# The opening phase: turning the prompt and sample rows, and splitting the PSUM copies between the scalar and vector engines

A Trainium2 kernel in raw Bass, reviewed for correctness before it was run.

## The reference

~~~python
import jax, jax.numpy as jnp
from jax import lax
import numpy as np
D_MODEL = 1024
BATCH = 1
SEQ = 512
DEPTH = 2
DEC_BATCH = 1
DEC_SEQ = 32
PAST_LEN = 256
CHUNK = 64
QBLK = 128
RBLK = 16
N_AB = (DEPTH + 1) // 2
N_CD = DEPTH // 2
A_HEADS = 4
A_DK = 128
A_DV = 128
B_HEADS = 4
B_DK = 64
B_DV = 128
B_GATE_RANK = 16
B_GATE_NORM = 16.0
C_HEADS = 8
C_HD = 64
D_HEADS = 8
D_KV_HEADS = 2
D_HD = 64
IDX_HEADS = 4
IDX_DIM = 64
IDX_TOPK_MAX = 256
IDX_SCALE = (IDX_DIM ** -0.5) * (IDX_HEADS ** -0.5)
FFN_HIDDEN = ((8 * D_MODEL // 3 + 255) // 256) * 256
AB_SIZES = (A_HEADS * A_DK, A_HEADS * A_DK, A_HEADS * A_DV, A_HEADS * A_DV,
            B_HEADS * B_DK, B_HEADS * B_DK, B_HEADS * B_DV, B_HEADS * B_DV, B_GATE_RANK)
AB_IN = sum(AB_SIZES)
AB_MIX = A_HEADS * A_DV + B_HEADS * B_DV
CD_SIZES = (C_HEADS * C_HD, C_HEADS * C_HD, C_HEADS * C_HD, C_HEADS,
            D_HEADS * D_HD, D_KV_HEADS * D_HD, D_KV_HEADS * D_HD, IDX_HEADS * IDX_DIM, IDX_DIM, IDX_HEADS)
CD_IN = sum(CD_SIZES)
CD_MIX = C_HEADS * C_HD + D_HEADS * D_HD
F32 = jnp.float32
kernel_name = "hybrid_stream_hgrn2_gla_fox_dsa"
def rmsnorm(x, g, eps=1e-6):
    xf = x.astype(F32)
    y = xf * lax.rsqrt(jnp.mean(xf * xf, axis=-1, keepdims=True) + eps) * g.astype(F32)
    return y.astype(x.dtype)
def split_cols(h, sizes):
    return jnp.split(h, [int(o) for o in np.cumsum(sizes)[:-1]], axis=-1)
def heads(z, n):
    return z.reshape(z.shape[:-1] + (n, z.shape[-1] // n))
def to_blocks(z, nb, blk):
    return z.reshape((z.shape[0], nb, blk) + z.shape[2:]).swapaxes(0, 1)
def from_blocks(z):
    return z.swapaxes(0, 1).reshape((z.shape[1], z.shape[0] * z.shape[2]) + z.shape[3:])
def gated_linear_recurrence(q, k, v, log_a, s0):
    t_len = q.shape[1]
    n_blk = -(-t_len // RBLK)
    pad = ((0, 0), (0, n_blk * RBLK - t_len), (0, 0), (0, 0))
    qb, kb, vb, ab = (to_blocks(jnp.pad(z.astype(F32), pad), n_blk, RBLK) for z in (q, k, v, log_a))
    causal = jnp.tril(jnp.ones((RBLK, RBLK), dtype=bool))
    def step(s, blk):
        qc, kc, vc, ac = blk
        b = jnp.cumsum(ac, axis=1)
        b_last = b[:, -1]
        q_dec = qc * jnp.exp(b)
        att = jnp.einsum('blhk,bmhk->bhlm', q_dec, kc * jnp.exp(-b))
        att = jnp.where(causal, att, 0.0)
        o = jnp.einsum('blhk,bhkv->blhv', q_dec, s) + jnp.einsum('bhlm,bmhv->blhv', att, vc)
        s_new = jnp.exp(b_last)[..., None] * s + jnp.einsum(
            'blhk,blhv->bhkv', kc * jnp.exp(b_last[:, None] - b), vc)
        return s_new, o
    s_final, o = lax.scan(step, s0.astype(F32), (qb, kb, vb, ab))
    return from_blocks(o)[:, :t_len], s_final
def ab_mixer(xn, w_in, w_out, lower_bound, a_gnorm, w_gk, b_gk, b_gnorm, s_a, s_b):
    bsz, t_len = xn.shape[:2]
    h = jnp.einsum('btd,de->bte', xn, w_in)
    a_q, a_f, a_i, a_g, b_q, b_k, b_v, b_g, b_lr = split_cols(h, AB_SIZES)
    f = lower_bound + (1.0 - lower_bound) * jax.nn.sigmoid(a_f.astype(F32))
    o_a, s_a_new = gated_linear_recurrence(
        heads(jax.nn.silu(a_q), A_HEADS), heads(1.0 - f, A_HEADS), heads(a_i, A_HEADS),
        heads(jnp.log(f), A_HEADS), s_a)
    o_a = rmsnorm(o_a, a_gnorm) * jax.nn.silu(heads(a_g, A_HEADS).astype(F32))
    gk = jnp.einsum('btr,rk->btk', b_lr, w_gk) + b_gk
    log_alpha = jax.nn.log_sigmoid(gk.astype(F32)) / B_GATE_NORM
    o_b, s_b_new = gated_linear_recurrence(
        heads(b_q * (B_DK ** -0.5), B_HEADS), heads(b_k, B_HEADS), heads(b_v, B_HEADS),
        heads(log_alpha, B_HEADS), s_b)
    o_b = rmsnorm(o_b, b_gnorm) * jax.nn.silu(heads(b_g, B_HEADS).astype(F32))
    o = jnp.concatenate([o_a.reshape(bsz, t_len, -1), o_b.reshape(bsz, t_len, -1)], axis=-1).astype(xn.dtype)
    return jnp.einsum('bte,ed->btd', o, w_out), s_a_new, s_b_new
def fox_attention(q, k_all, v_all, logf_all, q_start):
    bsz, tq, h, hd = q.shape
    s_len = k_all.shape[1]
    qblk = min(QBLK, tq)
    nb = tq // qblk
    cum = jnp.cumsum(logf_all.astype(F32), axis=1)
    cum_q = lax.slice_in_dim(cum, q_start, q_start + tq, axis=1)
    cum_t = cum.transpose(0, 2, 1)
    key_pos = jnp.arange(s_len)
    q_pos = q_start + jnp.arange(tq)
    def block(args):
        qb, cqb, pb = args
        logits = jnp.einsum('bqhd,bshd->bhqs', qb, k_all).astype(F32) * (hd ** -0.5)
        logits = logits + cqb.transpose(0, 2, 1)[..., None] - cum_t[:, :, None, :]
        logits = jnp.where(key_pos[None, None, None, :] <= pb[None, None, :, None], logits, -jnp.inf)
        p = jax.nn.softmax(logits, axis=-1)
        return jnp.einsum('bhqs,bshd->bqhd', p.astype(v_all.dtype), v_all)
    out = lax.map(block, (to_blocks(q, nb, qblk), to_blocks(cum_q, nb, qblk), q_pos.reshape(nb, qblk)))
    return from_blocks(out)
def dsa_attention(q, k_all, v_all, iq, iw, ik_all, q_start):
    bsz, tq, h, hd = q.shape
    s_len, g = k_all.shape[1], k_all.shape[2]
    topk = min(IDX_TOPK_MAX, s_len // 4)
    qblk = min(QBLK, tq)
    nb = tq // qblk
    key_chunk = jnp.arange(s_len) // CHUNK
    q_pos = q_start + jnp.arange(tq)
    gather_rows = jax.vmap(lambda rows, idx: rows[idx])
    def block(args):
        qb, iqb, iwb, pb = args
        q_chunk = pb // CHUNK
        score = jax.nn.relu(jnp.einsum('bqhd,bsd->bqhs', iqb, ik_all).astype(F32))
        score = jnp.einsum('bqhs,bqh->bqs', score, iwb.astype(F32)) * IDX_SCALE
        admissible = key_chunk[None, :] <= q_chunk[:, None]
        score = jnp.where(admissible[None], score, -jnp.inf)
        _, idx = lax.top_k(score, topk)
        valid = key_chunk[idx] <= q_chunk[None, :, None]
        k_sel = gather_rows(k_all, idx)
        v_sel = gather_rows(v_all, idx)
        qg = qb.reshape(bsz, qblk, g, h // g, hd)
        logits = jnp.einsum('bqgnd,bqkgd->bqgnk', qg, k_sel).astype(F32) * (hd ** -0.5)
        logits = jnp.where(valid[:, :, None, None, :], logits, -jnp.inf)
        p = jax.nn.softmax(logits, axis=-1)
        o = jnp.einsum('bqgnk,bqkgd->bqgnd', p.astype(v_sel.dtype), v_sel)
        return o.reshape(bsz, qblk, h, hd)
    out = lax.map(block, (to_blocks(q, nb, qblk), to_blocks(iq, nb, qblk), to_blocks(iw, nb, qblk),
                          q_pos.reshape(nb, qblk)))
    return from_blocks(out)
def cd_mixer(xn, w_in, f_bias, w_out, cache):
    bsz, t_len = xn.shape[:2]
    h = jnp.einsum('btd,de->bte', xn, w_in)
    c_q, c_k, c_v, c_f, d_q, d_k, d_v, d_iq, d_ik, d_iw = split_cols(h, CD_SIZES)
    c_q, c_k, c_v = heads(c_q, C_HEADS), heads(c_k, C_HEADS), heads(c_v, C_HEADS)
    c_logf = jax.nn.log_sigmoid(c_f.astype(F32) + f_bias.astype(F32))
    d_q, d_k, d_v = heads(d_q, D_HEADS), heads(d_k, D_KV_HEADS), heads(d_v, D_KV_HEADS)
    d_iq = heads(d_iq, IDX_HEADS)
    rows = (c_k, c_v, c_logf, d_k, d_v, d_ik)
    if cache is None:
        q_start, keys = 0, rows
    else:
        q_start = cache[0].shape[1]
        keys = [jnp.concatenate([c.astype(r.dtype), r], axis=1) for c, r in zip(cache, rows)]
    fk, fv, flogf, dk, dv, dik = keys
    o_c = fox_attention(c_q, fk, fv, flogf, q_start)
    o_d = dsa_attention(d_q, dk, dv, d_iq, d_iw, dik, q_start)
    o = jnp.concatenate([o_c.reshape(bsz, t_len, -1), o_d.reshape(bsz, t_len, -1)], axis=-1).astype(xn.dtype)
    return jnp.einsum('bte,ed->btd', o, w_out), rows
def swiglu(xn, w_in, w_out):
    gate, up = jnp.split(jnp.einsum('btd,df->btf', xn, w_in), 2, axis=-1)
    return jnp.einsum('btf,fd->btd', jax.nn.silu(gate) * up, w_out)
def run_trunk(x, hgrn_s, gla_s, cd_cache, norm_mix, norm_ffn, norm_final, ab_w_in, ab_w_out,
              hgrn_lb_logits, hgrn_gnorm, gla_w_gk, gla_b_gk, gla_gnorm, cd_w_in, cd_w_out,
              fox_f_bias, ffn_w_in, ffn_w_out):
    lbs = jnp.cumsum(jax.nn.softmax(hgrn_lb_logits.astype(F32), axis=0), axis=0)
    new_hgrn, new_gla, new_cd = [], [], []
    for layer in range(DEPTH):
        li = layer // 2
        xn = rmsnorm(x, norm_mix[layer])
        if layer % 2 == 0:
            y, sa, sb = ab_mixer(xn, ab_w_in[li], ab_w_out[li], lbs[li], hgrn_gnorm[li], gla_w_gk[li],
                                 gla_b_gk[li], gla_gnorm[li], hgrn_s[li], gla_s[li])
            new_hgrn.append(sa)
            new_gla.append(sb)
        else:
            cache = None if cd_cache is None else [c[li] for c in cd_cache]
            y, rows = cd_mixer(xn, cd_w_in[li], fox_f_bias[li], cd_w_out[li], cache)
            new_cd.append(rows)
        x = x + y
        x = x + swiglu(rmsnorm(x, norm_ffn[layer]), ffn_w_in[layer], ffn_w_out[layer])
    cd_rows = [jnp.stack([r[j] for r in new_cd]) for j in range(6)]
    return (rmsnorm(x, norm_final), jnp.stack(new_hgrn), jnp.stack(new_gla), *cd_rows)
def setup_inputs(seed: int = 0) -> dict:
    key = jax.random.key(seed)
    ks = iter(jax.random.split(key, 32))
    def nrm(shape, scale=1.0, offset=0.0):
        return offset + scale * jax.random.normal(next(ks), shape, dtype=F32)
    return {
        'x_prompt': nrm((BATCH, SEQ, D_MODEL)),
        'x_sample': nrm((DEC_BATCH, DEC_SEQ, D_MODEL)),
        'state_hgrn': nrm((N_AB, DEC_BATCH, A_HEADS, A_DK, A_DV), 0.5),
        'state_gla': nrm((N_AB, DEC_BATCH, B_HEADS, B_DK, B_DV), 1.0),
        'cache_fox_k': nrm((N_CD, DEC_BATCH, PAST_LEN, C_HEADS, C_HD)),
        'cache_fox_v': nrm((N_CD, DEC_BATCH, PAST_LEN, C_HEADS, C_HD)),
        'cache_fox_logf': jax.nn.log_sigmoid(nrm((N_CD, DEC_BATCH, PAST_LEN, C_HEADS), 0.5, 2.0)),
        'cache_dsa_k': nrm((N_CD, DEC_BATCH, PAST_LEN, D_KV_HEADS, D_HD)),
        'cache_dsa_v': nrm((N_CD, DEC_BATCH, PAST_LEN, D_KV_HEADS, D_HD)),
        'cache_dsa_ik': nrm((N_CD, DEC_BATCH, PAST_LEN, IDX_DIM)),
        'norm_mix': nrm((DEPTH, D_MODEL), 0.05, 1.0),
        'norm_ffn': nrm((DEPTH, D_MODEL), 0.05, 1.0),
        'norm_final': nrm((D_MODEL,), 0.05, 1.0),
        'ab_w_in': nrm((N_AB, D_MODEL, AB_IN), D_MODEL ** -0.5),
        'ab_w_out': nrm((N_AB, AB_MIX, D_MODEL), AB_MIX ** -0.5),
        'hgrn_lb_logits': nrm((N_AB + 1, A_HEADS * A_DK), 0.5),
        'hgrn_gnorm': nrm((N_AB, A_DV), 0.05, 1.0),
        'gla_w_gk': nrm((N_AB, B_GATE_RANK, B_HEADS * B_DK), B_GATE_RANK ** -0.5),
        'gla_b_gk': nrm((N_AB, B_HEADS * B_DK), 0.1),
        'gla_gnorm': nrm((N_AB, B_DV), 0.05, 1.0),
        'cd_w_in': nrm((N_CD, D_MODEL, CD_IN), D_MODEL ** -0.5),
        'cd_w_out': nrm((N_CD, CD_MIX, D_MODEL), CD_MIX ** -0.5),
        'fox_f_bias': nrm((N_CD, C_HEADS), 0.1, 2.0),
        'ffn_w_in': nrm((DEPTH, D_MODEL, 2 * FFN_HIDDEN), D_MODEL ** -0.5),
        'ffn_w_out': nrm((DEPTH, FFN_HIDDEN, D_MODEL), FFN_HIDDEN ** -0.5),
    }
def reference(x_prompt, x_sample, state_hgrn, state_gla, cache_fox_k, cache_fox_v, cache_fox_logf,
              cache_dsa_k, cache_dsa_v, cache_dsa_ik, norm_mix, norm_ffn, norm_final, ab_w_in, ab_w_out,
              hgrn_lb_logits, hgrn_gnorm, gla_w_gk, gla_b_gk, gla_gnorm, cd_w_in, cd_w_out, fox_f_bias,
              ffn_w_in, ffn_w_out):
    weights = (norm_mix, norm_ffn, norm_final, ab_w_in, ab_w_out, hgrn_lb_logits, hgrn_gnorm, gla_w_gk,
               gla_b_gk, gla_gnorm, cd_w_in, cd_w_out, fox_f_bias, ffn_w_in, ffn_w_out)
    bp = x_prompt.shape[0]
    zero_hgrn = jnp.zeros((N_AB, bp, A_HEADS, A_DK, A_DV), F32)
    zero_gla = jnp.zeros((N_AB, bp, B_HEADS, B_DK, B_DV), F32)
    (y_prompt, p_hgrn, p_gla, p_fox_k, p_fox_v, p_fox_logf, p_dsa_k, p_dsa_v, p_dsa_ik) = run_trunk(
        x_prompt, zero_hgrn, zero_gla, None, *weights)
    cd_cache = (cache_fox_k, cache_fox_v, cache_fox_logf, cache_dsa_k, cache_dsa_v, cache_dsa_ik)
    (y_sample, s_hgrn, s_gla, s_fox_k, s_fox_v, s_fox_logf, s_dsa_k, s_dsa_v, s_dsa_ik) = run_trunk(
        x_sample, state_hgrn, state_gla, cd_cache, *weights)
    return (y_prompt, y_sample, p_hgrn, p_gla, p_fox_k, p_fox_v, p_fox_logf, p_dsa_k, p_dsa_v, p_dsa_ik,
            s_hgrn, s_gla, s_fox_k, s_fox_v, s_fox_logf, s_dsa_k, s_dsa_v, s_dsa_ik)
_drawn_inputs = setup_inputs
def setup_inputs(seed=0):
    import zlib
    import numpy as np
    out = dict(_drawn_inputs(seed))
    spreads = {}
    factors = {}
    for name, (base, spread) in spreads.items():
        noise = np.random.default_rng([zlib.crc32(name.encode()), seed]).standard_normal(out[name].shape)
        drawn = base * np.exp(spread * noise) if base else spread * noise
        out[name] = __import__('jax').numpy.asarray(drawn.astype(out[name].dtype))
    for name, factor in factors.items():
        out[name] = (out[name] * factor).astype(out[name].dtype)
    return out
~~~

## The kernel before

This version passed the check below.

Parts that the change does not touch are left out, as marked.

~~~python
from contextlib import ExitStack
import concourse.bass as bass
from concourse import mybir
ALU = mybir.AluOpType
ACT = mybir.ActivationFunctionType
F32 = mybir.dt.float32
F32R = mybir.dt.float32r
BF16 = mybir.dt.bfloat16
U32 = mybir.dt.uint32
AX_X = mybir.AxisListType.X
P = 128
SLOTS = 4
LEAD = 2
class Chain:
    def __init__(self, eng, sem):
        self.eng, self.sem, self.n = eng, sem, 0
    def add(self, ins):
        ins.then_inc(self.sem, 1)
        self.n = self.n + 1
        return self.n
    def link(self, ins):
        self.add(ins)
        self.eng.wait_ge(self.sem, self.n)
def build(nc, I, O):
    D = I["x_prompt"].shape[2]
    TP = I["x_prompt"].shape[1]
    TS = I["x_sample"].shape[1]
    T = TP + TS
    KT = D // P
    NT = TP // P
    HALF = T // 2
    AH, ADK, ADV = I["state_hgrn"].shape[2:]
    BH, BDK, BDV = I["state_gla"].shape[2:]
    PAST, CH, HD = I["cache_fox_k"].shape[2:]
    DKV = I["cache_dsa_k"].shape[3]
    IDX = I["cache_dsa_ik"].shape[3]
    RANK = I["gla_w_gk"].shape[1]
    FH = I["ffn_w_out"].shape[1]
    FT = FH // P
    PART = 8
    BLK = 32
    MID = BLK // 2 - 1
    NB = TP // BLK
    CHUNK = 64
    KS = PAST + TS
    TOPP = min(256, TP // 4)
    TOPS = min(256, KS // 4)
    DH = 8
    EPS = 1e-6
    NEG = -1e30
    TAKEN = -3e38
    EW = 1024
# ... lines 53 to 60 left out
    AQ, AF, AI, AG = 0, AH * ADK, 2 * AH * ADK, 3 * AH * ADK
    BQ = AG + AH * ADV
    BK, BV = BQ + BH * BDK, BQ + 2 * BH * BDK
    BG = BV + BH * BDV
    BLR = BG + BH * BDV
    CQ, CK, CV = 0, CH * HD, 2 * CH * HD
    CF = 3 * CH * HD
    DQ = CF + CH
    DK = DQ + DH * HD
    TB = DK + DKV * HD
    OFG = DKV * HD + 4 * IDX + IDX + 4
    TBW = OFG + CH
# ... lines 73 to 80 left out
    NU = len(units)
    section(w_ab, AI, AH * ADV)
    C_LR = len(plan)
# ... lines 84 to 102 left out
    C_BV = len(plan)
# ... lines 104 to 116 left out
    C_F = [len(plan), 0]
# ... lines 118 to 130 left out
    C_CK = [len(plan) + t for t in range(4)]
    for t in range(4):
        plan.append(cols(w_cd, 0, KT, CK + t * P, P))
    C_CQ = []
    for t in range(4):
        if t == 2:
            C_CV = len(plan)
# ... lines 138 to 140 left out
    C_DK = len(plan) + 1
    C_DQ = [C_DK - 1] + [C_DK + t for t in range(1, 4)]
# ... lines 143 to 160 left out
    C_END = len(plan)
# ... lines 162 to 175 left out
    with ExitStack() as ctx:
        def sb(name, shape, dt=F32):
            return ctx.enter_context(nc.sbuf_tensor(name, shape, dt))
        sems = {}
        def sem(name):
            if name not in sems:
                sems[name] = ctx.enter_context(nc.semaphore(name))
# ... lines 183 to 198 left out
        AR = 17408
        arena = sb("arena", [P, AR])
        ps = ctx.enter_context(nc.psum_tensor("ps", [P, 8, 512], F32))
# ... lines 202 to 233 left out
        NPR = sum(r[1] for r in rows)
        def pc(name, k=0):
            return par[:, prow[name] + k:prow[name] + k + 1]
        eps_c = small[:, 0:1]
        QW = 2 * P
        NG = rows[0][1]
# ... lines 240 to 246 left out
        NR = 4
# ... lines 248 to 257 left out
        OWN = {C_O0 + 1: 4, C_O0 + 2: 6}
# ... lines 259 to 270 left out
        Y_BANK = [4, 2 - b_last, b_last, 6, 4]
# ... lines 272 to 310 left out
        PRE = {"a": 2, "b": 1}
        split = [(0, 0, 2 * P), (1, 2 * P, T)]
        NW = 5
# ... lines 314 to 321 left out
        W = TP + KS
# ... lines 323 to 353 left out
        SW = TBW - DKV * HD
# ... lines 355 to 375 left out
        TM = [0, C_BV, C_M1, C_CV]
        SECTIONS = [C_M1, C_CV]
        def pair_groups(t):
            return [(2 * t + e, tiles) for tiles in ([(0, 0, P), (1, P, 2 * P)], [(2, 0, 3 * P)], [(3, 0, 4 * P)]) for e in range(2)]
        OUT = [(0, 0), (0, 1), (0, 2), (0, 3), (0, None), (1, 0), (1, 1), (1, 2), (1, None), (1, 3)]
# ... lines 381 to 384 left out
        NX, NS = len(groups) // 2, len(groups) // 4
        ring = [2 * (jof[C_CQ[1]] % 2), 2 * (jof[C_CQ[1]] % 2) + 1, 4, 5, 2 * (jof[C_CV] % 2), 2 * (jof[C_CV] % 2) + 1]
        FILL = C_CQ[2:4] + [C_DQ[0], C_DK] + C_DQ[1:4]
        NF = 2 * len(FILL)
        KEYS_AT = [0, 1, 2, 3, 4, 9, 10]
        BEFORE_AT = [14, 15, 16, 17, 18, 19, 20, 21, 22, 23, 24]
        AFTER_AT = [13, 15, 17, 19, 22]
# ... lines 392 to 460 left out
        def _(pool):
            ch = Chain(pool, pool_s)
            def attention():
                lo_after = {min(2 * s + 5, 2 * NX - 1): [c] for s, c in hi_at.items()}
                lo_after[3] = [C_DQ[0], C_DK]
                for x in range(2 * NX):
                    pool.wait_ge(at_r, x + 1)
                    for j, (i, c, nk) in enumerate(groups[x][1] or [(NT, 0, KS)]):
                        p_ = prob[x % 4][:, c:c + nk]
                        ins = pool.tensor_scalar(p_, p_, rec[:, x % 4, j:j + 1], None, ALU.mult)
# ... lines 471 to 482 left out
            def low_rank_weights():
                pool.wait_ge(hi_done, C_LR + 1)
                ch.link(pool.memset(wg[:, :, RANK:BLK], 0.0))
                scale = par[:, prow["mix0"]:prow["mix0"] + KT].rearrange("p (k o) -> p k o", o=1).broadcast_to([P, KT, RANK])
                pool.tensor_tensor(wg[:, :, 0:RANK], wg[:, :, 0:RANK], scale, ALU.mult).then_inc(lo_done, 1)
            def lo(c, it=0):
# ... lines 489 to 539 left out
                    pool.tensor_tensor(tile, tile, rstd[:, :], ALU.mult).then_inc(k_scaled, 1)
            attention()
            los(C_F[1], C_END)
        @block.scalar
        def _(act):
            ch = Chain(act, act_s)
            def hi(c, it=0):
                if isinstance(it, int) and c >= C_END:
                    return
                s = c % SLOTS
                act.wait_ge(raw_landed[s], landed[c] + 16 * it)
                if isinstance(it, int) and c == C_LR:
                    act.activation(wg[:, :, 0:RANK], wg_raw, ACT.Copy).then_inc(hi_done, 1)
                    return
                if c >= SLOTS:
                    wait_done(act, c - SLOTS, it)
                act.activation(wh[:, s, :], raw[:, s, :], ACT.Copy).then_inc(hi_done, 1)
            def first_x():
                act.dma_start(gam_in, rows[0][0]).then_inc(s_gam, 16)
                act.dma_start(xs_in, I["x_sample"][0]).then_inc(x_landed[NT], 16)
                off = 0
                for src, n in rows[1:]:
                    act.dma_start(par_in[off:off + n, :], src).then_inc(s_par, 16)
                    off += n
                def x_hi(k):
                    act.wait_ge(xc_dve, max(2, k + 1))
                    act.activation(oh[:, k, :], xT[:, k, :], ACT.Copy, scale=pc("mix0", k)).then_inc(raw_hi, 1)
                def square(k):
                    if k >= 3:
                        act.wait_ge(s_acc, k - 2)
                    act.activation(acc if k == 0 else sq2[:, k % 2, :], xT[:, k, :], ACT.Square).then_inc(s_sq, 1)
                hi(0)
                act.wait_ge(x_turned, 3)
                act.activation(xT[:, 1, 0:TP], ps[:, 1, :], ACT.Copy).then_inc(xc_act, 1)
                act.wait_ge(s_part, 2)
                act.wait_ge(xc_act, 1)
                x_hi(1)
                square(0)
                square(1)
                for q in range(1, SLOTS):
                    hi(q)
                    x_hi(2 * q)
                    x_hi(2 * q + 1)
                    square(2 * q)
                    square(2 * q + 1)
                for c in range(SLOTS, SLOTS + LEAD):
                    hi(c)
            def pair_rows(n):
                act.wait_ge(s_nl, KT * (n + 1))
                for x, at in ((xh, 0), (xl, TS)):
                    act.activation(rows2[:, :, at:at + TS], x[:, :, TP:T], ACT.Copy).then_inc(rows_paired, 1)
            def first_norm():
                for k in range(KT):
                    if k == 4:
                        ahead(C_BV + 1)
                    act.wait_ge(s_nt, k + 1)
                    act.activation(xh[:, k, :], ntmp[:, k % NR, :], ACT.Copy).then_inc(s_nh, 1)
            def rms(n, b=6):
                act.wait_ge(s_ss, n + 1)
                act.wait_ge(s_const, 3)
                if n == 4:
                    for m, i0, i1 in token_tiles:
                        ins = act.activation(rcol[0:m, i0:i1], ps[0:m, b, HALF + i0:HALF + i1], ACT.Sqrt, bias=eps_c[0:m], scale=1.0 / D)
                    ins.then_inc(s_rt, 1)
                    return
                ch.add(act.activation(two(rstd), ps[:, b:b + 2, 0:HALF], ACT.Ln, bias=eps_c, scale=1.0 / D))
# ... lines 606 to 618 left out
            def next_x(n, c0, m):
                wait_freed(act, c0 + m if n != 3 else ("o1", m))
                if n < 4:
                    act.activation(xh[:, m, :], xT[:, m, :], ACT.Copy, scale=pc(norm_names[n], m)).then_inc(s_nh, 1)
                if m >= 3:
                    act.wait_ge(s_acc, (KT - 1) * n + m - 2)
                act.activation(acc if m == 0 else sq2[:, m % 2, :], xT[:, m, :], ACT.Square).then_inc(s_sq, 1)
            def ffn_part(l, cb, itp, hx, n, last=False):
                with act.Fori(0, n // 2) as i:
                    it = itp + i
                    for k in range(4):
# ... lines 630 to 633 left out
                        else:
                            wait_freed(act, cb + k, it)
                            act.activation(oh[:, bass.ds(i * 2 + k // 2, 1), :], fh[:, k // 2:k // 2 + 1, :],
                                           ACT.Copy).then_inc(f_hi, 1)
                if last:
                    for k in range(KT):
# ... lines 640 to 690 left out
            def turned_keys(u):
# ... lines 692 to 694 left out
                for b in range(2):
                    act.activation(ktm[:, 2 * b:2 * b + 2, :], ps[:, 4 + b, 0:2 * P].rearrange("p (i k) -> p i k", k=P), ACT.Copy)\
                       .then_inc(r_ktm, 1)
                act.activation(ktm[0:TS, NT, :], ps[0:TS, 5, 2 * P:3 * P], ACT.Copy).then_inc(r_ktm, 1)
            def states(u):
                kind, i, hs, s0 = unit(u)
# ... lines 701 to 719 left out
            def head_hi(u, e):
                h = heads_before[u] + e
                wait_freed(act, ("turn", u, e))
                act.activation(oh[:, unit(u)[2][e][3], :], osb, ACT.Copy).then_inc(o_hi, 1)
            def copy_rest(c0, N):
                act.activation(rest_sb[:, 0:N], ps[TS:2 * TS, 2 * (jof[c0] % 2), 0:N], ACT.Copy).then_inc(rest_copied, 1)
            def wait_rest(c0):
                act.wait_ge(rest_added, SECTIONS.index(c0) + 1)
# ... lines 728 to 735 left out
            def take_values(c0, v0, rows):
                for i in range(NT):
                    wait_tile(c0, i)
                    act.activation(val[:, i, v0:v0 + 512], ps[:, 4 + i, :], ACT.Copy, scale=rows[:, i:i + 1]).then_inc(s_val, 1)
            def take_sample_values(c0, v0):
                act.wait_ge(tile_done, NT * TM.index(c0) + 1)
# ... lines 742 to 755 left out
            act.wait_ge(s_const, 3)
            act.activation(ident_r[:, :], ident[0:TS, 0:TS], ACT.Copy).then_inc(rest_copied, 1)
            ahead(C_BV + 3 - LEAD + 1)
            take_sample_values(C_BV, AH * ADV)
# ... lines 760 to 788 left out
            def take(c, dst, scale=1.0):
                ahead(c)
                wait_done(act, c)
                act.activation(dst.rearrange("p (h t) -> p h t", h=2), pair(c), ACT.Copy, scale=scale).then_inc(frees(c), 1)
            def relus(n):
                m = P if n < 3 else TS
# ... lines 795 to 807 left out
            def attention():
# ... lines 809 to 816 left out
                def copy_turned(s):
# ... lines 818 to 825 left out
                    if tiles is None:
                        act.activation(pt[0][:, 0:2 * P], b[:, 0:2 * P], ACT.Copy)
                        act.activation(pt[0][0:TS, 2 * P:3 * P], b[0:TS, 2 * P:3 * P], ACT.Copy).then_inc(at_c[0], 1)
                    else:
                        n = tiles[-1][1] + tiles[-1][2]
                        act.activation(pt[0][:, 0:n], b[:, 0:n], ACT.Copy).then_inc(at_c[0], 1)
                def outputs(x):
                    dsa, t = OUT[pairs_end.index(x)]
                    act.wait_ge(at_v, x + 1)
                    b = ps[:, 6, :]
                    if t is not None:
                        act.activation(oh[:, 4 * dsa + t, 0:TP], b, ACT.Copy).then_inc(at_h, 1)
                        return
                    for e in range(2):
# ... lines 840 to 863 left out
                for s in range(2 * NS + 1):
# ... lines 865 to 875 left out
                    if s == 0:
                        act.wait_ge(cv_out, NT)
                        wait_freed(act, C_CV)
                        out_tm("fox_v", cv)
                    elif s == KEYS_AT[NT]:
                        act.wait_ge(k_taken, NT + 1)
                        out_tm("fox_k", k_out)
                    elif s == KEYS_AT[NT + 2]:
                        act.wait_ge(k_taken, NT + 3)
                        out_tm("dsa_k", k_out[:, :, 0:P])
# ... lines 886 to 891 left out
            for i in range(NT + 1):
# ... lines 893 to 895 left out
                else:
                    wait_tile(C_M1, i)
                act.activation(dv[0:m, i, :], ps[0:m, b, 0:P], ACT.Copy, scale=rcol[0:m, i:i + 1])
                act.activation(stage[0:m, i, :], ps[0:m, b, P:TBW], ACT.Copy, scale=rcol[0:m, i:i + 1]).then_inc(tb_out if i < NT else frees(C_M1), 1)
            ahead(C_CK[0])
            act.wait_ge(lf_biased, 2)
# ... lines 902 to 911 left out
            for r, parts in enumerate([[(0, 0, P, iqT[:, 0]), (1, 0, P, iqT[:, 1])], [(0, 0, IDX, ikT), (1, IDX, P, ikT)]]):
                act.wait_ge(i_turned, r + 1)
                if r == 1:
                    act.wait_ge(lf_turned, 1)
                    for n0, b, o, m in ((0, 4, 2 * P, 2 * P), (2 * P, 6, 2 * P, 2 * P), (TP + PAST, 5, 2 * P + TS, TS)):
                        act.activation(lf[:, n0:n0 + m], ps[0:CH, b, o:o + m], ACT.Copy).then_inc(lf_out, 1)
                for n, p0, p1, dst in parts:
                    for b, n0, n1 in split:
                        act.activation(dst[p0:p1, n0:n1], ps[p0:p1, 4 + 2 * n + b, 0:n1 - n0], ACT.Copy).then_inc(i_out, 1)
                take(C_CK[r + 1], kT[:, r + 1])
            relus(0)
# ... lines 923 to 935 left out
            for i in range(NT + 1):
# ... lines 937 to 939 left out
                else:
                    wait_tile(C_CV, i)
                act.activation(cv[0:m, i, :], ps[0:m, b, :], ACT.Copy, scale=rcol[0:m, i:i + 1]).then_inc(cv_out if i < NT else frees(C_CV), 1)
            attention()
            act.wait_ge(m1_out, 16 * 12)
# ... lines 945 to 952 left out
            for i in (1, 3):
                b = Y_BANK[i]
                act.wait_ge(y_turned, i + 1)
                act.activation(y_sb[:, i, :].rearrange("p (b t) -> p b t", b=2), ps[:, b:b + 2, :], ACT.Copy, scale=rcol[:, i:i + 1])\
                   .then_inc(y_scaled, 1)
        @block.tensor
        def _(pe):
            PASSES = ((wh, 0), (wh, 1), (wl, 0))
            def wait_pair(j, jx=0):
                if j >= 2 or not isinstance(jx, int):
                    pe.wait_ge(pair_free[j % 2], j // 2 + jx)
            def job(c, xs, it=0, n=KT, M=P, ready=None, ks=None, begin=True, end=True):
                if begin:
                    pe.wait_ge(lo_done, c + 1 + 4 * it)
                    if c not in OWN:
                        wait_pair(jof[c], 2 * it)
                s, b = c % SLOTS, bank(c)
                ks = ks or list(range(n))
                for k in ks:
                    if ready is not None:
                        ready(k)
                    for a, (w, x) in enumerate(PASSES):
                        for h in range(2):
                            mm = pe.matmul(ps[0:M, b + h, 0:HALF], w[:, s, k * M:(k + 1) * M],
                                           xs[x][:, k, h * HALF:(h + 1) * HALF],
                                           start=(begin and k == ks[0] and a == 0), stop=(end and k == ks[-1] and a == 2))
                if end:
                    mm.then_inc(chunk_done, 1)
            pe.wait_ge(s_const, 3)
            def keep_busy(n):
                for _ in range(n):
                    pe.matmul(ps[:, 7, 0:P], ident[:, :], ident[:, :], start=True, stop=True)
            def turn_in(q):
                pe.wait_ge(x_landed[q], 16)
                for k in (2 * q, 2 * q + 1):
                    if q == 1:
                        pe.wait_ge(*((xc_act, 1) if k % 2 else (xc_dve, 2)))
                    elif q > 1:
                        pe.wait_ge(xc_dve, k - 1)
                    for i in range(NT):
                        mm = pe.transpose(ps[:, k % 2, i * P:(i + 1) * P], x_in[:, i, k * P:(k + 1) * P], ident[:, :])
                    mm.then_inc(x_turned, 1)
            keep_busy(6)
            pe.wait_ge(s_gam, 16)
            pe.transpose(ps[:, 2, 0:NG], gam_in, ident[0:NG, 0:NG]).then_inc(s_part, 1)
            pe.wait_ge(x_landed[NT], 16)
            for k in range(KT):
                mm = pe.transpose(ps[:, 3, k * TS:(k + 1) * TS], xs_in[:, k * P:(k + 1) * P], ident[0:TS, 0:TS])
            mm.then_inc(x_turned, 1)
            turn_in(0)
            keep_busy(2)
            def turn_params():
                n = NPR - NG
                pe.wait_ge(s_par, 16 * (len(rows) - 1))
                pe.transpose(ps[:, 3, 2 * P + NG:2 * P + NPR], par_in, ident[0:n, 0:n]).then_inc(s_part, 1)
            def low_rank():
                pe.wait_ge(lo_done, C_LR + 1)
                wait_pair(jof[C_LR])
                for k0 in (0, 4):
                    for h in range(2):
                        for g in range(4):
                            mm = pe.matmul(ps[BLK * g:BLK * (g + 1), bank(C_LR) + h, 0:HALF], wg[:, k0 + g, :],
                                           xT[:, k0 + g, h * HALF:(h + 1) * HALF], start=(k0 == 0), stop=(k0 == 4), skip_group_check=True)
                mm.then_inc(lr_done, 1)
            def first_section():
                def product(q, kk, a, i):
                    k, (w, x) = 2 * q + kk, PASSES[a]
                    out = ps[:, 4 + i, :] if i < NT else ps[0:TS, 2 * (jof[0] % 2), :]
                    return pe.matmul(out, (oh, ol)[x][:, k, i * P:min(T, (i + 1) * P)], w[:, q, kk * 512:(kk + 1) * 512],
                                     start=(k == 0 and a == 0), stop=(k == KT - 1 and a == 2))
                for q in range(KT // 2 - 1):
                    pe.wait_ge(hi_done, q + 1)
                    for kk in range(2):
                        k = 2 * q + kk
                        for a in range(3):
                            if a == 0:
                                pe.wait_ge(raw_hi if k else raw_hi0, max(k, 1))
                            elif a == 1:
                                pe.wait_ge(raw_lo, k + 1)
                            elif kk == 0:
                                pe.wait_ge(lo_done, q + 1)
                            for i in range(NT + 1):
                                mm = product(q, kk, a, i)
                            if a == 0 and k < 3:
                                turn_in(k + 1)
                                if k == 0:
                                    turn_params()
                        if k == 5:
                            pe.wait_ge(xc_dve, KT)
                            norm(0, 0)
                    mm.then_inc(chunk_done, 1)
                q = KT // 2 - 1
                pe.wait_ge(raw_lo, KT)
                pe.wait_ge(lo_done, q + 1)
                for i in [NT] + list(range(NT)):
                    for kk in range(2):
                        for a in range(3):
                            mm = product(q, kk, a, i)
                    if i != NT - 1:
                        mm.then_inc(tile_done, 1)
                    if i == NT:
                        low_rank()
                mm.then_inc(chunk_done, 2)
            def norm(n, b=6):
                pe.wait_ge(s_acc, (KT - 1) * (n + 1))
                if n < 4:
                    for h in range(2):
                        mm = pe.matmul(ps[:, b + h, 0:HALF], ones[:, :], acc[:, h * HALF:(h + 1) * HALF], start=True, stop=True)
                if n in (0, 2, 4):
                    for i in range(NT + 1):
                        m = P if i < NT else TS
                        mm = pe.matmul(ps[0:m, b, HALF + i:HALF + i + 1], acc[:, i * P:i * P + m], ones[:, 0:1],
                                       start=True, stop=True)
# ... lines 1066 to 1081 left out
            def ffn_part(l, cb, itp, hx, n, first=False, last=False):
# ... lines 1083 to 1089 left out
                with pe.Fori(int(first), n // 2) as i:
                    for k in range(4):
                        job(cb + k, (xh, xl), itp + i, ready=xr)
                if last and l == 0:
                    turn_caches()
                with pe.Fori(0, 2) as i:
                    for k in range(4):
                        job(cb + 2 * n + k, (oh, ol), itp + i, n=n, ready=lambda k: pe.wait_ge(f_lo, FT * l + hx + k + 1))
            def ffn(l):
                for part in range(2):
                    ffn_part(l, C_F[l], part * 6, part * PART, PART, part == 0)
                ffn_part(l, C_F[l] + 48, 0, 2 * PART, FT - 2 * PART, last=True)
            def half_job(n):
# ... lines 1103 to 1112 left out
                for k in range(KT):
                    for a, (w, x) in enumerate(PASSES):
                        mm = pe.matmul(ps[:, 7, 0:HALF], w[:, c % SLOTS, k * P:(k + 1) * P], (xh, xl)[x][:, k, h * HALF:(h + 1) * HALF],
                                       start=(k == 0 and a == 0), stop=(k == KT - 1 and a == 2))
                mm.then_inc(chunk_done if h else fill_done, 1)
            def first_rows(n):
# ... lines 1119 to 1125 left out
                for k in range(4):
                    for a, (w, x) in enumerate(PASSES):
                        mm = pe.matmul(ps[:, 7, 0:HALF], w[:, c % SLOTS, k * 2 * P + e * P:k * 2 * P + (e + 1) * P],
                                       (oh, ol)[x][:, k, h * HALF:(h + 1) * HALF],
                                       start=(k == 0 and a == 0), stop=(k == 3 and a == 2))
                mm.then_inc(chunk_done if n % 4 == 3 else fill_done, 1)
            def last_rows(m, ks, begin=True, end=True):
# ... lines 1133 to 1136 left out
                for k in ks:
                    for a, (w, x) in enumerate(PASSES):
                        for h in range(2):
                            mm = pe.matmul(ps[:, b + h, 0:HALF], w[:, c % SLOTS, k * 2 * P + e * P:k * 2 * P + (e + 1) * P],
                                           (oh, ol)[x][:, 4 + k, h * HALF:(h + 1) * HALF],
                                           start=(begin and k == ks[0] and a == 0), stop=(end and k == ks[-1] and a == 2))
                if end:
                    mm.then_inc(chunk_done if e else o1_done, 1)
            def out_projection(c0, ready, m0=0):
                for m in range(m0, KT):
                    job(c0 + m, (oh, ol), ready=ready)
            def add_rest(c0, N):
                pe.wait_ge(rest_copied, SECTIONS.index(c0) + 2)
                pe.matmul(ps[0:TS, 2 * (jof[c0] % 2), 0:N], ident_r[:, :], rest_sb[:, 0:N], start=False, stop=True,
                          skip_group_check=True).then_inc(rest_added, 1)
            def second_section():
                def product(q, kk, i):
                    k, s = 2 * q + kk, (C_BV + q) % SLOTS
                    out = ps[:, 4 + i, :] if i < NT else ps[0:TS, 2 * (jof[C_BV] % 2), :]
                    for a, (w, x) in enumerate(PASSES):
                        mm = pe.matmul(out, (oh, ol)[x][:, k, i * P:min(T, (i + 1) * P)], w[:, s, kk * 512:(kk + 1) * 512],
                                       start=(k == 0 and a == 0), stop=(k == KT - 1 and a == 2))
                    return mm
# ... lines 1160 to 1311 left out
            for u in range(NU):
# ... lines 1313 to 1321 left out
                else:
                    heads = [k for k in range(KT) if k != unit(u)[2][0][3]]
                    job(C_O0, (oh, ol), ready=lambda k: pe.wait_ge(o_lo, KT - 1), ks=heads, end=False)
                outputs(u)
                for e in range(last(u) + 1):
# ... lines 1327 to 1361 left out
            def attention():
# ... lines 1363 to 1374 left out
                def masks(x):
# ... lines 1376 to 1383 left out
                    if dsa:
                        pe.wait_ge(mb_ready, max(1, tiles[-1][0]) if tiles else 4)
                    if tiles is None:
                        if dsa:
# ... lines 1388 to 1400 left out
                def logits(s):
# ... lines 1402 to 1407 left out
                    if tiles is None:
                        for x in pair_x:
                            L = lbank(x)
# ... lines 1411 to 1432 left out
                def values(s):
# ... lines 1434 to 1456 left out
                    for i, c, nk in tiles:
                        for kb in range(i + 1):
                            for x in (x0, x0 + 1):
                                (k, t, e, _, _, vcol, _, _, _), = heads_of(x)
                                mm = pe.matmul(ps[e * HD:(e + 1) * HD, 6, i * P:(i + 1) * P], v[:, kb, vcol],
                                               pt[x % 2][:, c + kb * P:c + (kb + 1) * P],
                                               start=(kb == 0), stop=(kb == i), skip_group_check=True)
                                if i == tiles[-1][0] and kb == i:
                                    mm.then_inc(at_v, 1)
                for s in range(2):
# ... lines 1467 to 1495 left out
            def turn_key(i):
                pe.wait_ge(fill_free, KEYS_AT[i] + 2)
                if i < NT:
                    for t in range(4):
                        mm = pe.transpose(ps[:, 7, t * P:(t + 1) * P], kT[:, t, i * P:(i + 1) * P], ident[:, :])
                elif i == NT:
                    for t in range(4):
                        mm = pe.transpose(ps[0:TS, 7, t * P:(t + 1) * P], kT[:, t, TP:T], ident[:, :])
                elif i == NT + 1:
                    for j in range(NT):
                        mm = pe.transpose(ps[:, 7, j * P:(j + 1) * P], kT[:, 0, j * P:(j + 1) * P], ident[:, :])
# ... lines 1507 to 1555 left out
                    mm = pe.transpose(ps[0:n, b + k // 4, (k % 4) * P:(k % 4 + 1) * P], x_out[:, k, i * P:i * P + n], ident[:, :])
                if KT - 1 in ks:
                    mm.then_inc(y_turned, 1)
            pe.wait_ge(x_scaled, KT - 1)
            turn_x(0, range(KT - 1))
            turn_x(1, range(KT - 1))
            pe.wait_ge(x_scaled, KT)
            turn_x(0, [KT - 1])
            turn_x(1, [KT - 1])
            turn_x(2, range(KT))
            norm(4)
            pe.wait_ge(s_rt, 3)
            turn_x(3, range(KT))
            pe.wait_ge(y_ready, 1)
            turn_x(NT, range(KT))
        @block.vector
        def _(dve):
            ch = Chain(dve, dve_s)
            def add_square(n, m):
                dve.wait_ge(s_sq, KT * n + m + 1)
                if m > 1:
                    dve.wait_ge(s_acc, (KT - 1) * n + m - 1)
                dve.tensor_tensor(acc, acc, sq2[:, m % 2, :], ALU.add).then_inc(s_acc, 1)
            def first_copy(k):
                dve.wait_ge(x_turned, k + 2)
                dve.tensor_copy(xT[:, k, 0:TP], ps[:, k % 2, :]).then_inc(xc_dve, 1)
            def first_lo(k):
                dve.wait_ge(raw_hi if k else raw_hi0, max(k, 1))
                dve.scalar_tensor_tensor(out=ol[:, k, :], in0=xT[:, k, :], scalar=pc("mix0", k), in1=oh[:, k, :].bitcast(F32),
                                         op0=ALU.mult, op1=ALU.subtract).then_inc(raw_lo, 1)
            dve.wait_ge(s_part, 1)
            dve.tensor_copy(par[:, 0:NG], ps[:, 2, 0:NG]).then_inc(s_part, 1)
            dve.wait_ge(x_turned, 1)
            dve.tensor_copy(xT[:, :, TP:T], ps[:, 3, 0:KT * TS].rearrange("p (k t) -> p k t", k=KT)).then_inc(xc_dve, 1)
            first_copy(0)
            dve.wait_ge(s_part, 2)
            dve.wait_ge(xc_dve, 2)
            dve.tensor_scalar(oh[:, 0, :], xT[:, 0, :], pc("mix0", 0), None, ALU.mult).then_inc(raw_hi0, 1)
            first_lo(0)
            first_lo(1)
            first_copy(2)
            first_copy(3)
            dve.wait_ge(s_part, 3)
            dve.tensor_copy(par[:, NG:NPR], ps[:, 3, 2 * P + NG:2 * P + NPR]).then_inc(s_part, 1)
            add_square(0, 1)
            first_lo(2)
            first_lo(3)
            for q in (2, 3):
                first_copy(2 * q)
                first_copy(2 * q + 1)
                add_square(0, 2 * q - 2)
                add_square(0, 2 * q - 1)
                first_lo(2 * q)
                first_lo(2 * q + 1)
            add_square(0, KT - 2)
            add_square(0, KT - 1)
            def first_norm():
                def lo_part(k):
                    dve.wait_ge(s_nh, k + 1)
                    dve.tensor_tensor(xl[:, k, :], ntmp[:, k % NR, :], xh[:, k, :].bitcast(F32), ALU.subtract).then_inc(s_nl, 1)
                for k in range(KT):
                    if k >= NR:
                        dve.wait_ge(s_nl, k - NR + 1)
                    dve.scalar_tensor_tensor(out=ntmp[:, k % NR, :], in0=xT[:, k, :], scalar=pc("mix0", k), in1=rstd[:, :],
                                             op0=ALU.mult, op1=ALU.mult).then_inc(s_nt, 1)
                    if k >= 1:
                        lo_part(k - 1)
                lo_part(KT - 1)
            def add_back(n, c0):
                def rest(m):
                    if n < 4:
                        dve.wait_ge(s_nh, KT * n + m + 1)
                        dve.scalar_tensor_tensor(out=xl[:, m, :], in0=xT[:, m, :], scalar=pc(norm_names[n], m),
                                                 in1=xh[:, m, :].bitcast(F32), op0=ALU.mult, op1=ALU.subtract).then_inc(s_nl, 1)
                    if m > 0:
                        add_square(n, m)
                for m in range(KT):
                    key = c0 + m if n != 3 else ("o1", m)
                    if n != 3:
                        wait_done(dve, c0 + m)
                    elif m % 2:
                        wait_done(dve, C_O1D + m // 2)
                    else:
                        dve.wait_ge(o1_done, m // 2 + 1)
                    dve.tensor_tensor(two(xT[:, m, :]), pair(key), two(xT[:, m, :]), ALU.add).then_inc(frees(key), 1)
                    if n == 4:
                        wait_freed(dve, c0 + m)
                        dve.tensor_scalar(x_out[:, m, :], xT[:, m, :], pc("final", m), None, ALU.mult).then_inc(x_scaled, 1)
                        rest(m)
                    elif m > 0:
                        rest(m - 1)
                if n < 4:
                    rest(KT - 1)
            def take_caches():
# ... lines 1650 to 1654 left out
                dve.tensor_copy(ikc, ps[:, 6, PAST:2 * PAST]).then_inc(c_out, 1)
                dve.tensor_copy(lf[:, TP:TP + PAST], ps[0:CH, 7, 0:PAST]).then_inc(c_out, 1)
            def ffn_part(l, cb, itp, hx, n, last=False):
                with dve.Fori(0, n // 2) as i:
                    it = itp + i
                    for k in range(2):
# ... lines 1661 to 1674 left out
                        hid = bass.ds(i * 2 + k, 1)
                        dve.tensor_tensor(ol[:, hid, :], fh[:, k:k + 1, :], oh[:, hid, :].bitcast(F32), ALU.subtract)\
                           .then_inc(f_lo, 1)
                if last and l == 0:
                    take_caches()
                if last:
                    add_back(2 * l + 2, cb + 2 * n)
                    return
                with dve.Fori(0, 2) as i:
                    for k in range(4):
                        c = cb + 2 * n + k
                        wait_done(dve, c, itp + i)
                        xv = xT[:, bass.ds(i * 4 + k, 1), :].rearrange("p k (h t) -> p (k h) t", h=2)
                        dve.tensor_tensor(xv, pair(c), xv, ALU.add).then_inc(frees(c), 1)
            def ffn(l):
# ... lines 1690 to 1698 left out
            def key_gates(u):
# ... lines 1700 to 1706 left out
                else:
                    key = ("gk", u)
                    dve.wait_ge(gk_done, i + 1)
                    dve.tensor_scalar(two(t2), pair(key), pc("bgk", i), None, ALU.add).then_inc(frees(key), 1)
                    wait_freed(dve, key)
                    dve.wait_ge(u_act, a0 + 1)
# ... lines 1713 to 1815 left out
            def head_lo(u, e):
# ... lines 1817 to 1819 left out
                wait_freed(dve, ("turn", u, e))
                dve.tensor_tensor(ol[:, hd, :], osb, oh[:, hd, :].bitcast(F32), ALU.subtract).then_inc(o_lo, 1)
            key_gates(0)
            decays(0)
# ... lines 1824 to 1951 left out
            def attention():
# ... lines 1953 to 1976 left out
                def outputs(x):
# ... lines 1978 to 1981 left out
                    if t is not None:
                        dve.tensor_tensor(ol[:, 4 * dsa + t, 0:TP], b, oh[:, 4 * dsa + t, 0:TP].bitcast(F32), ALU.subtract).then_inc(at_o, 1)
                        return
                    for e in range(2):
# ... lines 1986 to 2027 left out
            LATE, TWICE = (12, 19), (1, 4, 7, 10, 12, 14)
# ... lines 2029 to 2035 left out
            QUARTER = TOPP // 32
# ... lines 2037 to 2063 left out
_INS = ["x_prompt", "x_sample", "state_hgrn", "state_gla", "cache_fox_k", "cache_fox_v", "cache_fox_logf",
# ... lines 2065 to 2067 left out
_OUTS = ["y_prompt", "y_sample", "p_hgrn", "p_gla", "p_fox_k", "p_fox_v", "p_fox_logf", "p_dsa_k", "p_dsa_v",
         "p_dsa_ik", "s_hgrn", "s_gla", "s_fox_k", "s_fox_v", "s_fox_logf", "s_dsa_k", "s_dsa_v", "s_dsa_ik"]
def kernel(**inputs):
# ... lines 2071 to 2075 left out
    for name in _INS:
        a = np.ascontiguousarray(inputs[name])
        arrays[f"in_{name}"] = a
        I[name] = nc.dram_tensor(f"in_{name}", a.shape, mybir.dt.from_np(a.dtype), kind="ExternalInput").ap()
# ... lines 2080 to 2086 left out
    for name in _OUTS:
        O[name] = nc.dram_tensor(f"out_{name}", tuple(shapes[name]), F32, kind="ExternalOutput").ap()
# ... lines 2089 to 2092 left out
~~~

## The change

The change shortens the start of the kernel. The first two prompt tiles are transposed before the sample rows, and the copies of `x` out of PSUM are shared: the vector engine takes the even tiles from bank 0 and the scalar engine takes the odd tiles from bank 1. The first high part of `oh` is written in two pieces, prompt columns and sample columns, so the first matmuls can start before the sample columns are written. Waits on `x_turned`, `xc_dve`, `xc_act` and `raw_hi0` are renumbered to match.

~~~diff
--- before.py
+++ after.py
@@ -560,25 +560,28 @@
                 off = 0
                 for src, n in rows[1:]:
                     act.dma_start(par_in[off:off + n, :], src).then_inc(s_par, 16)
                     off += n
+                def x_copy(k):
+                    act.wait_ge(x_turned, k + 2 if k > 1 else 2)
+                    act.activation(xT[:, k, 0:TP], ps[:, 1, :], ACT.Copy).then_inc(xc_act, 1)
                 def x_hi(k):
-                    act.wait_ge(xc_dve, max(2, k + 1))
+                    act.wait_ge(*((xc_act, k // 2 + 1) if k % 2 else (xc_dve, k // 2 + 2)))
                     act.activation(oh[:, k, :], xT[:, k, :], ACT.Copy, scale=pc("mix0", k)).then_inc(raw_hi, 1)
                 def square(k):
                     if k >= 3:
                         act.wait_ge(s_acc, k - 2)
                     act.activation(acc if k == 0 else sq2[:, k % 2, :], xT[:, k, :], ACT.Square).then_inc(s_sq, 1)
                 hi(0)
-                act.wait_ge(x_turned, 3)
-                act.activation(xT[:, 1, 0:TP], ps[:, 1, :], ACT.Copy).then_inc(xc_act, 1)
+                x_copy(1)
                 act.wait_ge(s_part, 2)
-                act.wait_ge(xc_act, 1)
+                act.wait_ge(xc_dve, 2)
                 x_hi(1)
                 square(0)
                 square(1)
                 for q in range(1, SLOTS):
                     hi(q)
+                    x_copy(2 * q + 1)
                     x_hi(2 * q)
                     x_hi(2 * q + 1)
                     square(2 * q)
                     square(2 * q + 1)
@@ -984,23 +987,21 @@
                     pe.matmul(ps[:, 7, 0:P], ident[:, :], ident[:, :], start=True, stop=True)
             def turn_in(q):
                 pe.wait_ge(x_landed[q], 16)
                 for k in (2 * q, 2 * q + 1):
-                    if q == 1:
-                        pe.wait_ge(*((xc_act, 1) if k % 2 else (xc_dve, 2)))
-                    elif q > 1:
-                        pe.wait_ge(xc_dve, k - 1)
+                    if q > 0:
+                        pe.wait_ge(*((xc_act, q) if k % 2 else (xc_dve, max(1, q))))
                     for i in range(NT):
                         mm = pe.transpose(ps[:, k % 2, i * P:(i + 1) * P], x_in[:, i, k * P:(k + 1) * P], ident[:, :])
                     mm.then_inc(x_turned, 1)
             keep_busy(6)
             pe.wait_ge(s_gam, 16)
             pe.transpose(ps[:, 2, 0:NG], gam_in, ident[0:NG, 0:NG]).then_inc(s_part, 1)
+            turn_in(0)
             pe.wait_ge(x_landed[NT], 16)
             for k in range(KT):
                 mm = pe.transpose(ps[:, 3, k * TS:(k + 1) * TS], xs_in[:, k * P:(k + 1) * P], ident[0:TS, 0:TS])
             mm.then_inc(x_turned, 1)
-            turn_in(0)
             keep_busy(2)
             def turn_params():
                 n = NPR - NG
                 pe.wait_ge(s_par, 16 * (len(rows) - 1))
@@ -1031,15 +1032,18 @@
                                 pe.wait_ge(raw_lo, k + 1)
                             elif kk == 0:
                                 pe.wait_ge(lo_done, q + 1)
                             for i in range(NT + 1):
+                                if k == 0 and a == 0 and i == NT:
+                                    pe.wait_ge(raw_hi0, 2)
                                 mm = product(q, kk, a, i)
                             if a == 0 and k < 3:
                                 turn_in(k + 1)
                                 if k == 0:
                                     turn_params()
                         if k == 5:
-                            pe.wait_ge(xc_dve, KT)
+                            pe.wait_ge(xc_dve, 5)
+                            pe.wait_ge(xc_act, 4)
                             norm(0, 0)
                     mm.then_inc(chunk_done, 1)
                 q = KT // 2 - 1
                 pe.wait_ge(raw_lo, KT)
@@ -1576,38 +1580,38 @@
                 if m > 1:
                     dve.wait_ge(s_acc, (KT - 1) * n + m - 1)
                 dve.tensor_tensor(acc, acc, sq2[:, m % 2, :], ALU.add).then_inc(s_acc, 1)
             def first_copy(k):
-                dve.wait_ge(x_turned, k + 2)
-                dve.tensor_copy(xT[:, k, 0:TP], ps[:, k % 2, :]).then_inc(xc_dve, 1)
+                dve.wait_ge(x_turned, k + 2 if k else 1)
+                dve.tensor_copy(xT[:, k, 0:TP], ps[:, 0, :]).then_inc(xc_dve, 1)
             def first_lo(k):
-                dve.wait_ge(raw_hi if k else raw_hi0, max(k, 1))
+                dve.wait_ge(raw_hi if k else raw_hi0, k or 2)
                 dve.scalar_tensor_tensor(out=ol[:, k, :], in0=xT[:, k, :], scalar=pc("mix0", k), in1=oh[:, k, :].bitcast(F32),
                                          op0=ALU.mult, op1=ALU.subtract).then_inc(raw_lo, 1)
             dve.wait_ge(s_part, 1)
             dve.tensor_copy(par[:, 0:NG], ps[:, 2, 0:NG]).then_inc(s_part, 1)
-            dve.wait_ge(x_turned, 1)
-            dve.tensor_copy(xT[:, :, TP:T], ps[:, 3, 0:KT * TS].rearrange("p (k t) -> p k t", k=KT)).then_inc(xc_dve, 1)
             first_copy(0)
             dve.wait_ge(s_part, 2)
+            dve.wait_ge(xc_dve, 1)
+            dve.tensor_scalar(oh[:, 0, 0:TP], xT[:, 0, 0:TP], pc("mix0", 0), None, ALU.mult).then_inc(raw_hi0, 1)
+            dve.wait_ge(x_turned, 3)
+            dve.tensor_copy(xT[:, :, TP:T], ps[:, 3, 0:KT * TS].rearrange("p (k t) -> p k t", k=KT)).then_inc(xc_dve, 1)
             dve.wait_ge(xc_dve, 2)
-            dve.tensor_scalar(oh[:, 0, :], xT[:, 0, :], pc("mix0", 0), None, ALU.mult).then_inc(raw_hi0, 1)
+            dve.tensor_scalar(oh[:, 0, TP:T], xT[:, 0, TP:T], pc("mix0", 0), None, ALU.mult).then_inc(raw_hi0, 1)
             first_lo(0)
             first_lo(1)
             first_copy(2)
-            first_copy(3)
             dve.wait_ge(s_part, 3)
             dve.tensor_copy(par[:, NG:NPR], ps[:, 3, 2 * P + NG:2 * P + NPR]).then_inc(s_part, 1)
-            add_square(0, 1)
             first_lo(2)
             first_lo(3)
+            add_square(0, 1)
             for q in (2, 3):
                 first_copy(2 * q)
-                first_copy(2 * q + 1)
                 add_square(0, 2 * q - 2)
-                add_square(0, 2 * q - 1)
                 first_lo(2 * q)
                 first_lo(2 * q + 1)
+                add_square(0, 2 * q - 1)
             add_square(0, KT - 2)
             add_square(0, KT - 1)
             def first_norm():
                 def lo_part(k):
~~~

## The check

The check is the build for the chip, then a run in the instruction-level simulator with its race detector on. The run must end, and the outputs must be finite and agree with the reference within bounds. The ways it can end:

A. it passes
B. a data race: two accesses to the same memory (SBUF, PSUM or DRAM) that nothing orders, a PSUM bank conflict among them
C. a semaphore race: a wait that different increments can meet, or an increment or clear that is not ordered with a wait and can change what the wait sees
D. deadlock or hang: instructions wait on each other for ever, whether the build finds the cycle, the simulator stops, or the run times out
E. NaN or inf turns up in an output or on the way
F. wrong values: finite, but they differ from the reference by more than the check allows
G. a read of memory that was never written or still holds another tile's data, or an access out of bounds
H. the build refuses the kernel: no space, an operand or instruction that the hardware rules do not allow, or a check of the builder such as low-precision accumulation
I. the chip stops the program with an error

## The review, before the run

With KT = 8 and NT = 4, the semaphores count as follows after the change.

**New sequences**
- `x_turned`: tile 0 gives 1, tile 1 gives 2, the sample rows give 3, and tiles 2 to 7 give 4 to 9.
- `xc_dve`: `first_copy(0)` gives 1, the sample copy gives 2, and `first_copy(2)`, `(4)`, `(6)` give 3, 4, 5.
- `xc_act`: `x_copy(1)`, `(3)`, `(5)`, `(7)` give 1 to 4.

**PSUM banks 0 and 1, the riskiest place**
`turn_in` writes tile k into bank `k % 2`. Before that, the copy of tile k-2 must have left the bank. The guard is `pe.wait_ge(*((xc_act, q) if k % 2 else (xc_dve, max(1, q))))`.
- Odd tiles: k = 3, 5, 7 need `x_copy(1)`, `(3)`, `(5)`, which are `xc_act` 1, 2, 3. The wait gives 1, 2, 3, so they are safe.
- k = 2 needs `first_copy(0)`, which is 1. The wait gives 1, so it is safe.
- k = 4 needs `first_copy(2)`, which is 3. The wait gives 2, which the sample copy meets.
- k = 6 needs `first_copy(4)`, which is 4. The wait gives 3, which is only `first_copy(2)`.

The sample copy sits between the copies of tiles 0 and 2 and takes a count. `x_hi` allows for it with `k // 2 + 2`; `turn_in` does not. Since q > 0 here, `max(1, q)` is simply q.

**Other waits that might order k = 4**
Before `turn_in(2)`, the tensor engine has waited for `s_const` 3, `hi_done` 1 and:
- `raw_hi0` 2, `raw_lo` 1 and `lo_done` 1;
- `raw_hi` 1, `xc_act` 1 and `xc_dve` 1;
- the parameter and input DMAs.

On the vector engine `first_copy(2)` comes after `first_lo(0)` and `first_lo(1)`, and `raw_lo` 1 is only `first_lo(0)`. `raw_hi` 1 comes from `x_hi(1)`, which waited for `xc_dve` 2. `lo_done` 1 concerns weights alone.

None of these follows `first_copy(2)`. Its read of `ps[:, 0, :]` and the transposes of tile 4 into the same bank are therefore unordered.

About fifteen products separate the transposes of tiles 3 and 4. The copy may well finish in time and leave the values right, but a likely finish is not an order. The Trainium skill's PSUM page says tensor-engine writes and vector-engine reads must be guarded by bank and quadrant. Tile 6 repeats the fault: by then the tensor engine has added `raw_lo` 2 and `raw_hi` 2, and neither follows `first_copy(4)`.

**Checked and found safe**
- `x_turned` waits: `first_copy` waits for 1, 4, 6, 8, `x_copy` for 2, 5, 7, 9 and the sample copy for 3. All match.
- `x_hi`: even k waits for `xc_dve` 3, 4, 5 and odd k for `xc_act` 1 to 4. `act.wait_ge(xc_dve, 2)` covers the sample columns.
- `raw_hi0`: the prompt product waits for 1, the sample product for 2, and `first_lo(0)` for `k or 2`.
- `first_lo` on odd tiles reads data the scalar engine copied; `raw_hi` k implies that copy.
- `sq2`: `square(k)` waits for `s_acc` k-2. Each moved `add_square` follows a `first_lo` whose `raw_hi` is issued before the blocked square, so there is no cycle.
- Bank 3: `turn_params` follows `raw_hi0` 2, so the sample copy is done.
- `low_rank` reads all of `xT` after `xc_dve` 5 and `xc_act` 4, the new totals.
- `s_part` keeps its order of increments.
- Shapes and dtypes: the two `tensor_scalar` pieces cover 0:TP and TP:T, so no column of `oh[:, 0]` stays unwritten.

The place that deserves the least trust is the even branch of the wait in `turn_in`. A remaining doubt is whether an omitted line still waits for the old `xc_dve` total of 8, which would hang.

Chances: A 6, B 84, C 2, D 3, E 1, F 2, G 1, H 1, I 0.

Forecast: B

## The result

The version failed with a data race.

~~~text
PsumBankConflict: PSUM bank conflict (core 0): PE WRITE(ps) and the earlier DVE READ(ps) both use PSUM bank 0, partitions 0-31, and nothing orders them: the earlier instruction is DVE instruction #8 and engine PE is only synchronized with DVE instructions through #6. Two engines may not access one 2048-byte PSUM bank within the same 32-partition quadrant at the same time, reads included and whether or not their bytes overlap (here partitions 0-127 on DVE and 0-127 on PE): the bank is one single-ported RAM per partition and the hardware does not arbitrate. On trn2 the NEFF runs to completion and NRT reports TRAINIUM_NC_ERROR_TYPE_PSUM_COLLISION (NRT_EXEC_COMPLETED_WITH_ERR, code 1004), a colliding read can return corrupted data and a colliding Activation or DVE write is mostly dropped; measured for every pairing of a PE write, an Activation read or write and a DVE read or write in one block, clean across quadrants and across banks. Order the two with a semaphore wait, or put them on different banks. (neuron-cc's scheduler fences such pairs, in a pass concourse does not run; Tile serializes the accesses to each PSUM bank.)
Prior Instruction I-10629 : DVE TensorCopy wait:S[x_turned]>=4 out=[dt.float32@xT_set+1088:[[4352, 128], [1, 512]]] in=[dt.float32@ps_set:[[4096, 128], [1, 512]]]  update:S[x_copied_dve]++1
Current Instruction I-2624 :  PE Matmult wait:S[x_copied_dve]>=2 out=[dt.float32@ps_set:[[4096, 128], [1, 128]]] in=[dt.float32@ident_set:[[128, 128], [1, 128]], dt.float32@arena_set+512:[[17408, 128], [1, 128]]] start_tensor_calc=True stop_tensor_calc=True is_transpose=True tile_size=(128, 128) tile_position=(0, 0) 
~~~

## The repair

A later version passed the same check. Against the failing version:

~~~diff
--- before.py
+++ after.py
@@ -983,19 +983,19 @@
                     mm.then_inc(chunk_done, 1)
             pe.wait_ge(s_const, 3)
             def keep_busy(n):
                 for _ in range(n):
                     pe.matmul(ps[:, 7, 0:P], ident[:, :], ident[:, :], start=True, stop=True)
             def turn_in(q):
                 pe.wait_ge(x_landed[q], 16)
                 for k in (2 * q, 2 * q + 1):
                     if q > 0:
-                        pe.wait_ge(*((xc_act, q) if k % 2 else (xc_dve, max(1, q))))
+                        pe.wait_ge(*((xc_act, q) if k % 2 else (xc_dve, 1 if q == 1 else q + 1)))
                     for i in range(NT):
                         mm = pe.transpose(ps[:, k % 2, i * P:(i + 1) * P], x_in[:, i, k * P:(k + 1) * P], ident[:, :])
                     mm.then_inc(x_turned, 1)
             keep_busy(6)
             pe.wait_ge(s_gam, 16)
             pe.transpose(ps[:, 2, 0:NG], gam_in, ident[0:NG, 0:NG]).then_inc(s_part, 1)
             turn_in(0)
             pe.wait_ge(x_landed[NT], 16)
             for k in range(KT):
~~~

## Why

The fault is the even branch of the wait in `turn_in`:

`pe.wait_ge(*((xc_act, q) if k % 2 else (xc_dve, max(1, q))))`

Before the tensor engine writes tile k into bank `k % 2`, the copy of tile k-2 must have left that bank. Even tiles are copied by `first_copy`, which counts on `xc_dve`. The change also moved the copy of the sample columns between the copies of tiles 0 and 2, and that copy counts on `xc_dve` too.

| `xc_dve` | meaning |
|---|---|
| 1 | `first_copy(0)` |
| 2 | sample columns |
| 3 | `first_copy(2)` |
| 4 | `first_copy(4)` |
| 5 | `first_copy(6)` |

| tile | q | needs | wait before repair | wait after repair |
|---|---|---|---|---|
| 2 | 1 | 1 | 1 | 1 |
| 4 | 2 | 3 | 2 | 3 |
| 6 | 3 | 4 | 3 | 4 |

In the version before the change, the sample copy came first and `first_copy` took tiles 3, 5 and 7 as well, so `k - 1` fitted every even tile from 4 on. Afterwards the extra count falls after tile 0, so `q` fits tile 2 and is one short for tiles 4 and 6.

The message fits this count. The vector stream, in code order, is:
1. the `par` copy
2. `first_copy(0)`
3. the prompt part of `oh`
4. the sample copy
5. the sample part of `oh`
6. `first_lo(0)`
7. `first_lo(1)`
8. `first_copy(2)`

So "DVE instruction #8" is `first_copy(2)`. Its wait `x_turned` of 4 and its output at 1088 = 2 × 544 agree. The PE instruction waits for 2 and reads at +512 = 4 × 128, which agrees with tile 4, i = 0, if `x_in` starts the arena; its declaration is among the lines left out. "Only synchronized with DVE instructions through #6" is `first_lo(0)`, reached through `pe.wait_ge(raw_lo, k + 1)` at k = 0. That is two instructions short of the copy.

The repair changes only this expression, to `1 if q == 1 else q + 1`. Each even tile from 2 on then waits for the copy that frees its bank, so it orders the accesses and does not merely silence the check. It adds no cycle: `first_copy(2)` needs `x_turned` 4, raised by tile 2, and `first_copy(4)` needs 6, raised by tile 4. Tile 2 comes before the new wait of tile 4 in the tensor stream, and tile 4 before that of tile 6; the other waits in front of `first_copy(4)` (`s_part` 3, `raw_hi` up to 3, `s_sq` 2) need nothing later from the tensor engine than tile 3 and `turn_params`. The repaired version passed.

The rest of the change is unaffected and stands in the passing version: `x_copy`, the `x_hi` waits, the two-piece `oh[:, 0]`, the moved `add_square` calls, and the new totals before `norm(0, 0)`.

Not settled: the run stopped at tile 4, so the same shortfall at tile 6 follows from the arithmetic and was not run by itself. Nor is it shown whether the copy and the transpose would overlap in time, or whether any value would be wrong.

## On a chip

Yes, it could do harm if the two accesses overlap in time: the Trainium skill's PSUM page reports that a tensor-engine write and a vector-engine read of one bank and quadrant raise the collision error (status 1004), and that the colliding read mostly returns wrong data. Here that read is the copy of `x` into `xT`. Whether the intervening products would always leave the copy enough time on a chip is not run.

## The review in hindsight

The review was right in both letter and place. The deciding step was writing out `xc_dve` as 1, 2, 3, 4, 5 with an owner for each value, then comparing that with `max(1, q)`. This gave "k = 4 needs `first_copy(2)`, which is 3. The wait gives 2, which the sample copy meets."

It then searched the tensor engine's other waits for a hidden order, and found that `raw_lo` 1 reaches only `first_lo(0)`. That matches the tool's "through #6". It also treated the fifteen products in between as no order at all.

Its leftover doubt, an omitted line still waiting for the old total of 8, is closed by the repair: the later version passed with the new totals and changed only the one wait.

## What to carry to other kernels

When a change moves an instruction that shares a counting semaphore with others, list each value with the instruction that raises it, then recheck every wait on that semaphore against the list. A count that used to sit at the start may land in the middle, where a formula fits the first trip and is one short for the later ones. For PSUM, ask of each write which wait proves that the last read of that bank is complete. When the read is on another engine, instructions issued in between that carry no wait reaching that read do not order it, however long they take.
